# A change to a kernel

A Trainium2 kernel in raw Bass. Each change is traced through the code before it is run; then its result is given, and at the end why.

## The inputs

From the reference program:

~~~python
D_MODEL = 1024
BATCH = 1
SEQ = 256
DEPTH = 2
CHUNK = 64
N_A = DEPTH // 2
N_B = DEPTH - N_A
N_DENSE = (DEPTH + 1) // 2
N_MOE = DEPTH // 2
CONV_WIDTH = 31
HEAD_DIM = 64
N_HEADS = D_MODEL // HEAD_DIM
N_KV_HEADS = 4
GROUP = N_HEADS // N_KV_HEADS
WINDOW_CHUNKS = 2
NUM_BUCKETS = 32
MAX_DISTANCE = 128
D_FF = 2816
N_EXPERTS = 8
TOP_K = 2
D_FF_EXPERT = 3584
EPS = 1e-6
kernel_name = "yoco_conformer_swa_sink_moe"
_drawn_inputs = setup_inputs
def setup_inputs(seed: int = 0) -> dict:
    key = jax.random.key(seed)
    ks = jax.random.split(key, 32)
    f32 = jnp.float32
    def nrm(k, shape, fan_in):
        return jax.random.normal(k, shape, f32) * (fan_in ** -0.5)
    def gain(k, shape):
        return jnp.ones(shape, f32) + 0.01 * jax.random.normal(k, shape, f32)
    def small(k, shape, scale=0.01):
        return scale * jax.random.normal(k, shape, f32)
    D = D_MODEL
    return {
        "x": jax.random.normal(ks[0], (BATCH, SEQ, D), f32),
        "norm_mix_g": gain(ks[1], (DEPTH, D)),
        "norm_ffn_g": gain(ks[2], (DEPTH, D)),
        "conv_pw1_w": nrm(ks[3], (N_A, D, 2 * D), D),
        "conv_pw1_b": small(ks[4], (N_A, 2 * D)),
        "conv_dw_w": nrm(ks[5], (N_A, CONV_WIDTH, D), CONV_WIDTH),
        "conv_dw_b": small(ks[6], (N_A, D)),
        "conv_ln_g": gain(ks[7], (N_A, D)),
        "conv_ln_b": small(ks[8], (N_A, D)),
        "conv_pw2_w": nrm(ks[9], (N_A, D, D), D),
        "conv_pw2_b": small(ks[10], (N_A, D)),
        "kv_norm_g": gain(ks[11], (D,)),
        "w_k": nrm(ks[12], (D, N_KV_HEADS * HEAD_DIM), D),
        "w_v": nrm(ks[13], (D, N_KV_HEADS * HEAD_DIM), D),
        "w_q": nrm(ks[14], (N_B, D, N_HEADS * HEAD_DIM), D),
        "attn_sinks": small(ks[15], (N_B, N_HEADS), 0.5),
        "w_o": nrm(ks[16], (N_B, N_HEADS * HEAD_DIM, D), N_HEADS * HEAD_DIM),
        "rel_bias": small(ks[17], (NUM_BUCKETS, N_HEADS), 0.5),
        "ffd_w_gate": nrm(ks[18], (N_DENSE, D, D_FF), D),
        "ffd_w_up": nrm(ks[19], (N_DENSE, D, D_FF), D),
        "ffd_w_down": nrm(ks[20], (N_DENSE, D_FF, D), D_FF),
        "moe_router_w": nrm(ks[21], (N_MOE, D, N_EXPERTS), D),
        "moe_router_b": small(ks[22], (N_MOE, N_EXPERTS)),
        "moe_w_gate": nrm(ks[23], (N_MOE, N_EXPERTS, D, D_FF_EXPERT), D),
        "moe_w_up": nrm(ks[24], (N_MOE, N_EXPERTS, D, D_FF_EXPERT), D),
        "moe_w_down": nrm(ks[25], (N_MOE, N_EXPERTS, D_FF_EXPERT, D), D_FF_EXPERT),
        "final_norm_g": gain(ks[26], (D,)),
    }
def setup_inputs(seed=0):
    import zlib
    import numpy as np
    out = dict(_drawn_inputs(seed))
    spreads = {}
    factors = {'kv_norm_g': 8.0,
     'attn_sinks': 64.0,
     'final_norm_g': 31.468,
     'conv_ln_b': 2.895,
     'moe_router_b': 8.0}
    for name, (base, spread) in spreads.items():
        noise = np.random.default_rng([zlib.crc32(name.encode()), seed]).standard_normal(out[name].shape)
        drawn = base * np.exp(spread * noise) if base else spread * noise
        out[name] = __import__('jax').numpy.asarray(drawn.astype(out[name].dtype))
    for name, factor in factors.items():
        out[name] = (out[name] * factor).astype(out[name].dtype)
    return out
~~~

## The kernel

This version passes the check below. Parts that the changes do not touch are left out, as marked.

~~~python
import math
from contextlib import ExitStack
import numpy as np
import concourse.bass as bass
from concourse import mybir
P = 128
S = 256
D = 1024
TT = S // P
DC = D // P
HALF = 512
CONV = 31
CHUNK = 64
HEADS, KV_HEADS, HD = 16, 4, 64
GROUP = HEADS // KV_HEADS
BAND = 2 * CHUNK
# ... lines 17 to 30 left out
U_FFD = U_PW2 + PW2_UNITS
U_KV = U_FFD + FFD_UNITS
# ... lines 33 to 42 left out
CV_MIX0, CV_MIX1, CV_FFN0, CV_FFN1, CV_KV, CV_PW1B, CV_DWB, CV_LNG, CV_LNB, CV_ROWS = (0, 8, 16, 24, 32, 40, 56, 64, 72,
# ... lines 44 to 51 left out
def spread(ap, dim, n):
    shape = list(ap.shape)
    shape[dim] = n
    return ap.broadcast_to(shape)
# ... lines 56 to 76 left out
def trunk(nc, x, norm_mix_g, norm_ffn_g, conv_pw1_w, conv_pw1_b, conv_dw_w, conv_dw_b, conv_ln_g,
# ... lines 78 to 81 left out
    with ctx:
        def sb(name, shape, dt=F32):
            return ctx.enter_context(nc.sbuf_tensor(name, shape, dt))
        def sem(name):
            return ctx.enter_context(nc.semaphore(name))
# ... lines 87 to 101 left out
        prob = sb("prob", [P, 2, TT, GROUP, BAND])
        bias = sb("bias", [P, 2, TT, GROUP, BAND])
# ... lines 104 to 106 left out
        X = sb("X", [P, TT, D])
        R1 = sb("R1", [P, 2048])
        R2 = sb("R2", [P, DC * (S + CONV - 1)])
        R3 = sb("R3", [P, 3136])
        ident = sb("ident", [P, P])
        ones = sb("ones", [P, P])
# ... lines 113 to 117 left out
        rstd = sb("rstd", [P, 5, TT])
# ... lines 119 to 131 left out
        PB = [ctx.enter_context(nc.psum_tensor(f"bank{b}", [P, HALF], F32)) for b in range(8)]
# ... lines 133 to 135 left out
        hT = R1[:, :].rearrange("p (k s) -> p k s", k=DC)
        hTb = both[:, CHUNK:CHUNK + 2 * DC * S].rearrange("p (k a s) -> p k a s", k=DC, a=2)
        hTh, hTl = hTb[:, :, 0, :], hTb[:, :, 1, :]
# ... lines 139 to 146 left out
        vB = R1[:, 0:PE_CHUNKS * S].rearrange("p (k s) -> p k s", k=PE_CHUNKS)
        taps = prob[:, :, :, :, :].rearrange("p b t h k -> p (b t h) k")
        ln_std = R1[:, 1024:1280]
        ln_rstd = R1[:, 1280:1536]
        diag = R3[:, 2560:2816].rearrange("p (t c) -> p t c", t=TT)
# ... lines 152 to 157 left out
            return (qh[:, 0:2, :], ql[:, 0:2, :]) if i == FB - 1 else (facth, factl)
        fsil = R3[:, 0:1024].rearrange("p (b c) -> p b c", b=2)
        fact = R3[:, 1024:2048].rearrange("p (b j s) -> p b j s", b=2, j=2)
        frest = R2[:, 0:2048].rearrange("p (b a c s) -> p b a c s", b=2, a=2, c=2)
# ... lines 162 to 167 stand in the diff
        xgh = both[:, 2 * CHUNK + 2 * D:2 * CHUNK + 3 * D].rearrange("p (k s) -> p k s", k=DC)
        xgl = both[:, 2 * CHUNK + 3 * D:2 * CHUNK + 4 * D].rearrange("p (k s) -> p k s", k=DC)
        hn = prob[:, :, :, :, :].rearrange("p b t h k -> p b (t h k)")
        hnh = both[:, CHUNK:CHUNK + TT * D].rearrange("p (t d) -> p t d", t=TT)
# ... lines 172 to 208 left out
        consts = sem("consts")
        cv_T = sem("cv_T")
        cv_ready = sem("cv_ready")
        squares = sem("squares")
# ... lines 213 to 218 stand in the diff
        sig_ready = sem("sig_ready")
        glu_ready = sem("glu_ready")
        tap_act = sem("tap_act")
# ... lines 222 to 232 left out
        x_upd = sem("x_upd")
        dve = sem("dve_chain")
        fsil_ready = sem("fsil_ready")
        frest_ready = sem("frest_ready")
# ... lines 237 to 242 stand in the diff
        scores_done = sem("scores_done")
        biased = sem("biased")
        nmax_ready = sem("nmax_ready")
# ... lines 246 to 320 left out
        def product_done(eng, n, later=0):
            if n < U_FFD:
                eng.wait_ge(units_used, n + 1)
            else:
                eng.wait_ge(halves_used, later * PASS_HALVES + half_no(n, 1) + 1)
# ... lines 326 to 339 left out
        def xT_bank(k):
            return PB[4 + k // 2][:, (k % 2) * S:(k % 2 + 1) * S]
        def own_bank(g):
            return 4 + 2 * (g % 2)
# ... lines 344 to 349 left out
        def _(sp):
# ... lines 351 to 357 left out
            for t in range(TT):
                sp.dma_start(X[:, t, :], x[0, t * P:(t + 1) * P, :]).then_inc(x_in[t], 16)
# ... lines 360 to 414 left out
            sp.dma_start(gF, spread(final_norm_g.rearrange("(a d) -> a d", a=1), 0, P)).then_inc(gf_in, 16)
            for t in range(TT):
                for half in range(2):
                    cols = slice(half * HALF, (half + 1) * HALF)
                    sp.wait_ge(final_ready, 2 * t + half + 1)
                    sp.dma_start(out[0, t * P:(t + 1) * P, cols], X[:, t, cols]).then_inc(stored, 16)
            sp.wait_ge(stored, 16 * 2 * TT)
        @block.gpsimd
        def _(pool):
            pool.memset(ident[:, :], 0.0).then_inc(consts, 1)
            pool.memset(ones[:, :], 1.0 / D).then_inc(consts, 1)
            pool.memset(mhalf[:, :], -0.5).then_inc(consts, 1)
            pool.memset(eps[:, :], EPS).then_inc(consts, 1)
            pool.memset(upad[:, :, 0:CONV - 1], 0.0).then_inc(consts, 1)
            pool.wait_ge(consts, 5)
            pool.affine_select(out=ident[:, :], in_=ident[:, :], compare_op=ALU.not_equal, fill=1.0, base=0,
                               pattern=[[-1, P]], channel_multiplier=1).then_inc(consts, 1)
            def root(n, t):
                pool.wait_ge(ms_ready, TT * n + t + 1)
                pool.tensor_tensor(rstd[:, n, t:t + 1], ms[:, n, t:t + 1], mhalf[:, t:t + 1],
# ... lines 435 to 438 left out
            pool.dma_start(pw2_bias, spread(conv_pw2_b, 0, P)).then_inc(pw2b_in, 16)
            pool.dma_start(sinks[:, :], spread(attn_sinks, 0, P)).then_inc(late_in, 16)
            pool.dma_start(rb[:, :], spread(moe_router_b, 0, P)).then_inc(late_in, 16)
            pool.dma_start(rw[:, :, :], moe_router_w[0].rearrange("(k p) e -> p k e", p=P)).then_inc(router_in, 16)
            pool.dma_start(gB[:, :], spread(norm_ffn_g[1:2, :], 0, P)).then_inc(router_in, 16)
            pool.wait_ge(bias_row, 1)
            pool.dma_start(scratch, spread(small[0:HEADS, 0:DELTAS].rearrange("h (a d) -> h a d", a=1), 1, CHUNK))\
# ... lines 446 to 449 left out
            pool.memset(ones[:, :], 1.0).then_inc(consts, 1)
            for t in range(TT):
                root(2, t)
            pool.wait_ge(xT_done, 3 * 4)
            pool.iota(iota_i, pattern=[[1, S]], base=0, channel_multiplier=0).then_inc(consts, 1)
            pool.iota(slot_i[:, :], pattern=[[-P, 2]], base=0, channel_multiplier=1).then_inc(slot_count, 1)
            pool.memset(tri, 1.0).then_inc(consts, 1)
            pool.wait_ge(consts, 9)
            pool.affine_select(out=tri, in_=tri, compare_op=ALU.is_gt, fill=0.0, base=0,
                               pattern=[[1, P]], channel_multiplier=-1).then_inc(consts, 1)
            pool.memset(KT[:, 0:CHUNK], 0.0).then_inc(kv_pads, 1)
            pool.memset(VB[0:64, 0, :], 0.0).then_inc(kv_pads, 1)
            pool.wait_ge(bias_out, 16)
            def load_bias(g):
                src = bass.AP(tensor=scratch.tensor, offset=GROUP * g * CHUNK * DELTAS + CHUNK - 1,
                              ap=[[DELTAS - 1, CHUNK], [CHUNK * DELTAS, GROUP], [1, BAND]])
                for r in range(2):
                    for t in range(TT):
                        pool.dma_start(bias[64 * r:64 * r + 64, g % 2, t, :, :], src).then_inc(bias_in[g], 16)
            def cut_bias(g):
                pool.wait_ge(bias_in[g], 64)
                pool.memset(bias[0:64, g % 2, 0, :, 0:CHUNK], -1e30).then_inc(bias_cut, 1)
# ... lines 472 to 475 left out
            for g in range(KV_HEADS):
                pool.wait_ge(rden_ready, g + 1)
                for t in range(TT):
                    pool.tensor_tensor(prob[:, g % 2, t], prob[:, g % 2, t],
# ... lines 480 to 486 stand in the diff
                pool.wait_ge(x_upd, B_X + 2 * (t + 1))
                pool.tensor_tensor(hn[:, t, :], X[:, t, :], gB[:, :], ALU.mult).then_inc(hn_ready, 1)
                root(3, t)
            pool.wait_ge(gains_ready, 1)
            for t in range(TT):
                pool.tensor_scalar(first[:, t, :], first[:, t, :], g1[:, t:t + 1], None, ALU.mult)
                ins = pool.tensor_scalar(second[:, t, :], second[:, t, :], g2[:, t:t + 1], None, ALU.mult)
            ins.then_inc(gate_step, 1)
            pool.wait_ge(gate_step, 1)
            pool.tensor_tensor(comb, first, second, ALU.add).then_inc(gate_step, 1)
# ... lines 497 to 500 left out
            for t in range(TT):
                pool.tensor_scalar(hn[:, t, :], hn[:, t, :], rstd[:, 3, t:t + 1], None, ALU.mult).then_inc(hn_scaled, 1)
# ... lines 503 to 505 left out
            for t, part in enumerate((0, 1, 0)):
                pool.dma_start(sum_rows[t * P:(t + 1) * P, :], X[:, part, :]).then_inc(sums_begun, 16)
# ... lines 508 to 511 left out
            with pool.Fori(0, final) as i:
                pool.wait_ge(idx_ready, i + 1)
                pool.tensor_tensor(row_seen[:, 0:1], spare_row[:, :], spare_row[:, :], ALU.add)
                pool.tensor_copy(row_now[:, :], row_next[:, :]).then_inc(idx_moved, 1)
                pool.wait_ge(idx_ready, i + 2)
                pool.tensor_tensor(row_seen[:, 1:2], spare_row[:, :], spare_row[:, :], ALU.add)
# ... lines 518 to 521 left out
                pool.tensor_tensor(row_seen[:, 2:3], spare_row[:, :], spare_row[:, :], ALU.add)
                pool.indirect_dma_start(out=sum_rows[:, :],
                                        out_offset=bass.IndirectOffsetOnAxis(ap=row_now[:, 0:1], axis=0),
                                        in_=y_rows[:, :], in_offset=None, compute_op=ALU.add).then_inc(y_added, 16)
                pool.wait_ge(y_added, 16 * i + 16)
            for t in range(TT):
                pool.dma_start(X[:, t, :], sum_rows[t * P:(t + 1) * P, :]).then_inc(x_back[t], 16)
# ... lines 529 to 531 left out
        def _(sa):
            vectors = [(CV_MIX0, norm_mix_g.rearrange("l (k p) -> (l k) p", p=P)),
                       (CV_FFN0, norm_ffn_g.rearrange("l (k p) -> (l k) p", p=P)),
                       (CV_KV, kv_norm_g.rearrange("(k p) -> k p", p=P)),
# ... lines 536 to 541 left out
            def norm_square(n, t, junk):
                if n == 0:
                    sa.wait_ge(x_in[t], 16)
                else:
                    sa.wait_ge(x_upd, 4 * (n - 1) + 2 * (t + 1))
                sa.activation(junk[:, t * D:(t + 1) * D], X[:, t, :], ACT.Square,
# ... lines 548 to 551 left out
            def norm_out(n, dst, gain):
                for k in (0, 1, 4, 5):
                    sa.wait_ge(xT_done, 4 * n + k // 2 + 1)
                    sa.mul(dst[:, k, :], xT_bank(k), cv[:, gain + k:gain + k + 1]).then_inc(hT_act, 1)
# ... lines 556 to 559 left out
            def make_taps(some):
                for m, (c, w) in some:
                    if m >= DIAGS:
                        sa.wait_ge(tap_used, m - DIAGS + 1)
                    sa.mul(taps[:, m % DIAGS, :], ident[:, :], dw[:, c, w:w + 1]).then_inc(tap_act, 1)
            for c in range(DC):
# ... lines 566 to 573 left out
                sa.activation(sig[:, c % 2, :], PB[2 + c // 2 % 2][:, (c % 2) * S:(c % 2 + 1) * S], ACT.Sigmoid,
                              bias=cv[:, CV_PW1B + DC + c:CV_PW1B + DC + c + 1]).then_inc(sig_ready, 1)
            def taps_to(c):
                return SHARED_TAPS + CONV * (c - DVE_CHUNKS)
            def conv_out(c):
                sa.wait_ge(tap_used, taps_to(c))
                sa.activation(v_chunk(c), PB[4 + c - DVE_CHUNKS][:, 0:S], ACT.Identity,
                              bias=cv[:, CV_DWB + c:CV_DWB + c + 1]).then_inc(v_act, 1)
# ... lines 582 to 594 left out
            for t in range(TT):
                sa.wait_ge(var_done, t + 1)
                sa.activation(ln_std[:, t * P:(t + 1) * P], PB[3 - t][:, 0:P], ACT.Sqrt,
                              bias=eps[:, 0:1]).then_inc(std_ready, 1)
            sa.activation(warm[:, 1:2], eps[:, 0:1], ACT.Silu).then_inc(tables, 1)
            for t in range(TT):
                for c in range(DC):
                    sa.wait_ge(vn_ready, 2 * t + (1 if c < DVE_CHUNKS else 2))
                    sa.activation(tokens(sq[:, c, :], t), tokens(v_chunk(c), t), ACT.Silu,
                                  bias=cv[:, CV_LNB + c:CV_LNB + c + 1],
                                  scale=cv[:, CV_LNG + c:CV_LNG + c + 1]).then_inc(s_ready, 1)
            def high_parts(n, later=0):
                for h in range(2):
# ... lines 608 to 611 left out
                    sa.copy(wh[:, place(n, h), :], ring_half(n, h)).then_inc(wh_ready, 1)
            def norm_high(n, dst, gain):
                for k in range(DC):
                    sa.wait_ge(xT_done, 4 * n + k // 2 + 1)
                    sa.mul(dst[:, k, :], xT_bank(k), cv[:, gain + k:gain + k + 1]).then_inc(h_high, 1)
            def fact_high(i):
                if 0 < i < FB - 1:
                    product_done(sa, dense_at["d", i - 1])
                sa.wait_ge(fact_ready, i + 1)
                sa.copy(fact_parts(i)[0], fact[:, i % 2]).then_inc(facth_ready, 1)
            high_parts(dense_at["g", 0])
            high_parts(dense_at["u", 0])
            norm_squares(1, R1)
            norm_high(1, hTh, CV_FFN0)
            for i in range(FB):
                product_done(sa, dense_at["g", i])
                if i >= 2:
                    sa.wait_ge(fact_ready, i - 1)
                for c in range(2):
                    sa.copy(frest[:, i % 2, 0, c, :], PB[4 + c][:, S:]).then_inc(frest_ready, 1)
# ... lines 632 to 634 left out
                product_done(sa, dense_at["u", i])
                for c in range(2):
                    sa.copy(frest[:, i % 2, 1, c, :], PB[6 + c][:, S:]).then_inc(frest_ready, 1)
                if 0 < i < FB - 1:
                    high_parts(dense_at["g", i + 1])
                fact_high(i)
                if i + 1 < FB:
# ... lines 642 to 661 stand in the diff
                sa.mul(QT[:, 2 * g:2 * g + 2, :], q_bank(g)[:, :], HD ** -0.5).then_inc(q_ready, 1)
            def exps(g):
                sa.wait_ge(nmax_ready, 2 * g + 1)
                for t in range(TT):
                    for r in range(GROUP):
                        sa.activation(prob[:, g % 2, t, r, :], prob[:, g % 2, t, r, :], ACT.Exp,
                                      bias=softm[:, g, 1, t, r:r + 1], accum_out=softm[:, g, 3, t, r:r + 1])
                sa.wait_ge(nmax_ready, 2 * g + 2)
                sa.activation(softm[:, g, 4], softm[:, g, 2], ACT.Exp).then_inc(exp_done, 1)
            def probs_T(g):
                for t in range(TT):
                    sa.wait_ge(pT_done, TT * g + t + 1)
                    sa.copy(probT[:, g % 2, t], PB[own_bank(g) + t][:, :]).then_inc(pT_act, 1)
# ... lines 675 to 693 left out
            def router_in_T(t):
                sa.wait_ge(hrT_done, t + 1)
                sa.copy(tokens(hrT[:, 0:4, :], t), PB[4 + 2 * t][:, :].rearrange("p (k s) -> p k s", k=4))\
                    .then_inc(hrT_act, 1)
            def token_high(t):
                sa.wait_ge(hn_ready, t + 1)
                sa.wait_ge(rstd_ready, 3 * TT + t + 1)
                sa.mul(hnh[:, t, :], hn[:, t, :], rstd[:, 3, t:t + 1]).then_inc(hnh_ready, 1)
            norm_square(3, 0, R1)
            router_in_T(0)
            norm_square(3, 1, R1)
# ... lines 705 to 710 left out
            def take_rows():
                for half in range(2):
                    sa.wait_ge(rows_done, half + 1)
                    sa.copy(xg_rows[:, half * HALF:(half + 1) * HALF], PB[5 + half][:, :]).then_inc(rows_ready, 1)
            def take_xg(i):
                for q in range(2):
                    sa.wait_ge(gathered, 2 * i + q + 1)
                    sa.copy(xgh[:, 4 * q:4 * q + 4, :], PB[5 + q][:, :].rearrange("p (k s) -> p k s", k=4))\
# ... lines 719 to 722 left out
            def silu(i, b):
                product_done(sa, expert_at["g", b, 1], i)
                sa.activation(act, PB[0][:, :], ACT.Silu).then_inc(sil_ready, 1)
            def act_high(i, b):
                sa.wait_ge(actT_done, i * EB + (b + 1))
                sa.copy(ath[:, :, :], PB[2][:, :].rearrange("p (j s) -> p j s", j=4)).then_inc(ath_ready, 1)
            def expert_pass(i, last):
# ... lines 730 to 736 left out
                sa.copy(gate_now[:, :], slot_sums[:, 2:3]).then_inc(gate_moved, 1)
                if last:
                    sa.wait_ge(place_done, 1)
                    sa.copy(placeT[:, :], PB[7][:, 0:S]).then_inc(place_ready, 1)
# ... lines 741 to 753 left out
                product_done(sa, expert_at["d", EB - 1, 1], i)
                for half in range(2):
                    cols = slice(half * HALF, (half + 1) * HALF)
                    if last:
                        sa.mul(yh[:, cols], PB[3 + half][:, :], gate_now[:, 0:1]).then_inc(y_high, 1)
                    else:
                        sa.mul(y_rows[:, cols], PB[3 + half][:, :], gate_now[:, 0:1]).then_inc(y_ready, 1)
# ... lines 761 to 772 left out
            for t in range(TT):
                sa.wait_ge(x_final, t + 1)
                sa.activation(R1[:, t * D:(t + 1) * D], X[:, t, :], ACT.Square,
                              accum_out=ss[:, 4, t:t + 1]).then_inc(squares, 1)
        @block.tensor
        def _(pe):
# ... lines 779 to 782 left out
            def keep_busy(bank, n):
                for _ in range(n):
                    pe.matmul(PB[bank][:, 0:P], ident[:, :], ident[:, :], start=True, stop=True)
            pe.wait_ge(consts, 6)
# ... lines 787 to 792 stand in the diff
                    for k in range(DC):
                        mm = pe.matmul(xT_bank(k)[:, t * P:(t + 1) * P], X[:, t, k * P:(k + 1) * P], diag[:, t, :],
                                       start=True, stop=True)
                        if t == TT - 1 and k % 2:
                            mm.then_inc(xT_done, 1)
            def h_ready(n, k):
                pe.wait_ge(hT_dve if k // 2 % 2 else hT_act, 4 * n + k // 4 * 2 + k % 2 + 1)
            norm_T(0)
            pe.wait_ge(taps_in, 32)
            for c in range(DC):
                mm = pe.transpose(PB[3][:, 32 * c:32 * c + CONV], rows[32:32 + CONV, c * P:(c + 1) * P],
                                  ident[32:32 + CONV, 32:32 + CONV])
# ... lines 805 to 824 left out
            def add_to_mean(chunks):
                for c in chunks:
# ... lines 827 to 830 left out
                    mm = pe.matmul(PB[7][:, 0:S], ones[:, :], v_chunk(c), start=(c == 0), stop=(c == DC - 1))
# ... lines 832 to 845 left out
            for t in range(TT):
                for c in range(DC):
                    pe.wait_ge(sq_ready, 2 * t + (1 if c < DVE_CHUNKS else 2))
                    mm = pe.matmul(PB[3 - t][:, 0:P], ones[:, :], tokens(sq[:, c, :], t), start=(c == 0),
# ... lines 850 to 873 left out
            def column_product(n, banks, act_parts, ready):
                for h in range(2):
                    split_done(pe, n, h)
                    for q in range(4):
                        k = 4 * h + q
                        ready(k)
                        for c in range(2):
                            mm = three_passes(banks(c), parts(n, h, slice(q * S + c * P, q * S + (c + 1) * P)),
# ... lines 882 to 884 left out
            def row_product(n, banks, act_parts, first, last):
# ... lines 886 to 888 left out
                for h, t in order:
                    if t == 0:
                        split_done(pe, n, h)
                    for half in range(2):
                        mm = three_passes(banks(t, half)[:, :],
                                          [a[:, h, t * P:(t + 1) * P] for a in act_parts],
                                          parts(n, h, slice(half * HALF, (half + 1) * HALF)),
# ... lines 896 to 900 left out
            def wide_product(n, banks, ready):
                for h in range(2):
                    split_done(pe, n, h)
                    for q in range(4):
                        k = 4 * h + q
                        ready(k)
                        for c in range(2):
                            wide, narrow = parts(n, h, slice(q * S + c * P, q * S + (c + 1) * P))
                            pe.matmul(banks[c][:, :], wide, hTb[:, k, :, :].rearrange("p a s -> p (a s)"),
                                      start=(k == 0), stop=False)
                            mm = pe.matmul(banks[c][:, 0:S], narrow, hTh[:, k, :], start=False, stop=(k == DC - 1))
                    mm.then_inc(halves_used, 1)
            norm_T(1)
# ... lines 914 to 923 left out
            def dense_out(i):
                pe.wait_ge(factl_ready, i + 1)
                if i == 0:
                    pe.wait_ge(x_upd, A_X)
                row_product(dense_at["d", i], x_bank, fact_parts(i), i == 0, i == FB - 1)
            dense_in(0)
            for i in range(1, FB):
# ... lines 931 to 941 stand in the diff
                        split_done(pe, U_KV + 1, k // 4)
                    mm = three_passes(PB[1][:, t * S:(t + 1) * S], (tokens(hTh[:, k, :], t), tokens(hTl[:, k, :], t)),
                                      parts(U_KV + 1, k // 4, slice(k % 4 * S, (k % 4 + 1) * S)),
                                      k == 0, k == DC - 1)
            mm.then_inc(halves_used, 2)
            def query_product(g):
# ... lines 948 to 954 stand in the diff
                column_product(U_Q + g, lambda c: q_bank(g)[:, c * S:(c + 1) * S], (qh, ql), ready)
# ... lines 956 to 962 stand in the diff
                    pe.wait_ge(o_ready, g - 1)
                for t in range(TT):
                    for c in range(2):
                        for r in range(GROUP):
                            q0, a = t * P + c * CHUNK, 64 * (r % 2)
                            at = (2 * t + r // 2) * BAND
                            mm = pe.matmul(PB[own_bank(g) + r % 2][64 * c:64 * c + 64, at:at + BAND],
# ... lines 970 to 972 left out
            def values(g):
                for t in range(TT):
                    pe.wait_ge(prob_ready, TT * g + t + 1)
# ... lines 976 to 982 stand in the diff
                    pairs = probT[:, g % 2, t].rearrange("p (j r) q -> p r j q", r=2)
                    for r in range(2):
                        for c in range(2):
                            mm = pe.matmul(o[64 * r:64 * r + 64, :, c * CHUNK:(c + 1) * CHUNK],
                                           VB[:, 2 * t + c, g * HD:(g + 1) * HD],
                                           pairs[:, r, :, c * CHUNK:(c + 1) * CHUNK], start=True, stop=True)
                mm.then_inc(pv_done, 1)
# ... lines 990 to 996 stand in the diff
            query_product(0)
            query_product(1)
            scores(0)
# ... lines 1000 to 1012 left out
            for t in range(TT):
                pe.wait_ge(x_upd, B_X + 2 * (t + 1))
                for k in range(DC):
                    mm = pe.transpose(PB[4 + 2 * t + k // 4][:, k % 4 * P:(k % 4 + 1) * P], X[:, t, k * P:(k + 1) * P],
                                      ident[:, :])
# ... lines 1018 to 1030 left out
            pe.wait_ge(consts, 10)
            pe.matmul(PB[2][:, 0:E], tri, mask[:, 0, :], start=True, stop=True)
            pe.matmul(PB[2][:, E:2 * E], tri, mask[:, 1, :], start=True, stop=False)
            pe.matmul(PB[2][:, E:2 * E], ones[:, :], mask[:, 0, :], start=False, stop=True).then_inc(rank_done, 1)
            pe.matmul(PB[3][:, 0:E], ones[:, :], mask[:, 0, :], start=True, stop=False)
            pe.matmul(PB[3][:, 0:E], ones[:, :], mask[:, 1, :], start=False, stop=True).then_inc(counts_done, 1)
# ... lines 1037 to 1155 left out
        def _(ve):
# ... lines 1157 to 1167 left out
            def scale_diag(n, t):
                root_done(n, t)
                ve.tensor_scalar(diag[:, t, :], ident[:, :], rstd[:, n, t:t + 1], None, ALU.mult)\
                    .then_inc(diag_ready, 1)
            def norm_out(n, dst, gain):
                for k in (2, 3, 6, 7):
                    ve.wait_ge(xT_done, 4 * n + k // 2 + 1)
                    ve.tensor_scalar(dst[:, k, :], xT_bank(k), cv[:, gain + k:gain + k + 1], None, ALU.mult)\
                        .then_inc(hT_dve, 1)
            def add_mix(n, t):
# ... lines 1178 to 1181 left out
                for half in range(2):
                    xs = X[:, t, half * HALF:(half + 1) * HALF]
                    ve.tensor_tensor(xs, x_bank(t, half)[:, :], xs, ALU.add).then_inc(x_upd, 1)
# ... lines 1185 to 1188 left out
            ve.wait_ge(consts, 6)
# ... lines 1190 to 1199 left out
            ve.wait_ge(xT_done, 4)
            for t in range(TT):
                ve.tensor_tensor(X[:, t, :], X[:, t, :], pw2_bias, ALU.add).then_inc(x_biased, 1)
            ve.wait_ge(cv_ready, 2)
            def glu(c):
                ve.wait_ge(sig_ready, c + 1)
                ve.scalar_tensor_tensor(out=upad[:, c, CONV - 1:], in0=PB[c // 2 % 2][:, (c % 2) * S:(c % 2 + 1) * S],
                                        scalar=cv[:, CV_PW1B + c:CV_PW1B + c + 1], in1=sig[:, c % 2, :],
                                        op0=ALU.add, op1=ALU.mult).then_inc(glu_ready, 1)
# ... lines 1209 to 1245 left out
            for t in range(TT):
# ... lines 1247 to 1250 left out
                ve.tensor_tensor(tokens(vA, t), tokens(vA, t), spread(r, 1, DVE_CHUNKS), ALU.mult)\
                    .then_inc(vn_ready, 1)
                ve.tensor_tensor(tokens(vB, t), tokens(vB, t), spread(r, 1, PE_CHUNKS), ALU.mult)\
# ... lines 1254 to 1260 left out
            def norm_low(high_part, low_part, gain):
                for k in range(DC):
                    if k % 2 == 0:
                        norm_parts[0] += 2
                        ve.wait_ge(h_high, norm_parts[0])
                    ve.scalar_tensor_tensor(out=low_part[:, k, :], in0=xT_bank(k), scalar=cv[:, gain + k:gain + k + 1],
                                            in1=high_part[:, k, :].bitcast(F32), op0=ALU.mult,
                                            op1=ALU.subtract).then_inc(h_low, 1)
            ve.wait_ge(router_in, 32)
            ve.tensor_tensor(rw[:, :, :], rw[:, :, :],
                             spread(cv[:, CV_FFN1:CV_FFN1 + DC].rearrange("p (k a) -> p k a", a=1), 2, E),
                             ALU.mult).then_inc(rwg_ready, 1)
            ve.wait_ge(late_in, 32)
            ve.tensor_scalar(nsinks[:, :], sinks[:, :], -1.0, None, ALU.mult).then_inc(nsinks_ready, 1)
# ... lines 1275 to 1281 left out
            norm_low(hTh, hTl, CV_FFN0)
            for i in range(FB):
                product_done(ve, dense_at["g", i])
                for c in range(2):
                    ve.wait_ge(frest_ready, 4 * i + c + 1)
                    ins = ve.tensor_tensor(fsil[:, i % 2, c * S:(c + 1) * S], PB[4 + c][:, 0:S], frest[:, i % 2, 0, c, :],
                                           ALU.add)
                ins.then_inc(fsum_ready, 1)
                low_parts(dense_at["d", i - 1] if i else dense_at["g", 1])
                product_done(ve, dense_at["u", i])
                for c in range(2):
                    ve.wait_ge(frest_ready, 4 * i + 2 + c + 1)
                    link(ve.tensor_tensor(fact[:, i % 2, c, :], PB[6 + c][:, 0:S], frest[:, i % 2, 1, c, :], ALU.add))
                ve.wait_ge(fsil_ready, i + 1)
                ve.tensor_tensor(fact[:, i % 2].rearrange("p j s -> p (j s)"),
                                 fact[:, i % 2].rearrange("p j s -> p (j s)"), fsil[:, i % 2, :],
                                 ALU.mult).then_inc(fact_ready, 1)
# ... lines 1299 to 1302 left out
                    .then_inc(factl_ready, 1)
                if i + 1 < FB:
                    low_parts(dense_at["u", i + 1])
            low_parts(dense_at["d", FB - 1])
# ... lines 1307 to 1315 stand in the diff
                    ve.wait_ge(q_high, k + 2)
                ve.scalar_tensor_tensor(out=ql[:, k, :], in0=xT_bank(k), scalar=cv[:, CV_MIX1 + k:CV_MIX1 + k + 1],
                                        in1=qh[:, k, :].bitcast(F32), op0=ALU.mult, op1=ALU.subtract)\
# ... lines 1319 to 1331 stand in the diff
            ve.wait_ge(nsinks_ready, 1)
            ve.wait_ge(consts, 8)
            ve.wait_ge(slot_count, 1)
            link(ve.tensor_copy(slot_no[:, :], slot_i[:, :]))
            link(ve.tensor_scalar(spare_row[:, :], slot_no[:, 0:1], float(S), None, ALU.add))
            link(ve.memset(token_cols[:, :, 1:2], 1.0))
            for t in range(TT):
                link(ve.tensor_scalar(token_cols[:, t, 0:1], slot_no[:, 0:1], float(t * P - S), None, ALU.add))
            link(ve.tensor_scalar(slot_no[:, 1:2], slot_no[:, 0:1], -1.0, None, ALU.mult))
# ... lines 1341 to 1344 left out
            def softmax_front(g):
                ve.wait_ge(bias_in[g], 64)
                ve.wait_ge(bias_cut, g + 1)
                ve.wait_ge(scores_done, g + 1)
# ... lines 1349 to 1358 stand in the diff
                ve.scalar_tensor_tensor(out=softm[:, g, 1], in0=softm[:, g, 0], scalar=-1.0, in1=nsk, op0=ALU.mult,
                                        op1=ALU.min).then_inc(nmax_ready, 1)
                ve.wait_ge(nmax_ready, 2 * g + 1)
                ve.tensor_tensor(softm[:, g, 2], softm[:, g, 1], sk, ALU.add).then_inc(nmax_ready, 1)
            def softmax_sum(g):
                ve.wait_ge(exp_done, g + 1)
                link(ve.tensor_tensor(softm[:, g, 3], softm[:, g, 3], softm[:, g, 4], ALU.add))
                ve.reciprocal(softm[:, g, 5], softm[:, g, 3]).then_inc(rden_ready, 1)
            def heads_out(g):
                ve.wait_ge(pv_done, g + 1)
                o = PB[own_bank(g)][:, :].rearrange("p (t j q) -> p t j q", t=TT, j=2)
                hi = hTh[:, 2 * g:2 * g + 2, :].rearrange("p j (t q) -> p t j q", t=TT)
                lo = hTl[:, 2 * g:2 * g + 2, :].rearrange("p j (t q) -> p t j q", t=TT)
# ... lines 1372 to 1399 left out
            def token_low(t):
                ve.wait_ge(hnh_ready, t + 1)
                ve.scalar_tensor_tensor(out=hnl[:, t, :], in0=hn[:, t, :], scalar=rstd[:, 3, t:t + 1],
                                        in1=hnh[:, t, :].bitcast(F32), op0=ALU.mult,
                                        op1=ALU.subtract).then_inc(hnl_ready, 1)
            def choose(t):
                root_done(3, t)
                ve.wait_ge(logits_done, t + 1)
                link(ve.scalar_tensor_tensor(out=logit[:, t, :], in0=PB[t][:, 0:E], scalar=rstd[:, 3, t:t + 1],
                                             in1=rb[:, :], op0=ALU.mult, op1=ALU.add))
# ... lines 1410 to 1420 left out
            ve.tensor_tensor(mask, first, second, ALU.add).then_inc(mask_ready, 1)
# ... lines 1422 to 1435 left out
            ve.tensor_tensor(g2, gexp, g1, ALU.mult).then_inc(gains_ready, 1)
# ... lines 1437 to 1445 left out
            def take_rows(i):
# ... lines 1447 to 1449 left out
                ve.scalar_tensor_tensor(out=slot_sums[:, 3:4], in0=slot_sums[:, 1:2], scalar=slot_no[:, 1:2],
                                        in1=slot_sums[:, 0:1], op0=ALU.mult, op1=ALU.add).then_inc(row_step, 1)
                ve.wait_ge(row_step, 2 * i + 2)
                ve.tensor_tensor(row_next[:, :], slot_sums[:, 3:4], spare_row[:, :], ALU.add).then_inc(idx_ready, 1)
# ... lines 1454 to 1481 left out
            def gate_up(i, b):
                ve.wait_ge(sil_ready, i * EB + (b + 1))
                product_done(ve, expert_at["u", b, 1], i)
                ve.tensor_tensor(act, PB[1][:, :], act, ALU.mult).then_inc(act_ready, 1)
            def add_share(t, banks):
                ve.wait_ge(x_back[t], 16)
                for half in range(2):
                    ve.wait_ge(o_done, 2 * t + half + 1)
                    xs = X[:, t, half * HALF:(half + 1) * HALF]
                    ve.tensor_tensor(xs, PB[banks[half]][:, :], xs, ALU.add).then_inc(o_added, 1)
# ... lines 1492 to 1536 left out
            def final_scale(t, half):
                cols = slice(half * HALF, (half + 1) * HALF)
                root_done(4, t)
                ve.scalar_tensor_tensor(out=X[:, t, cols], in0=X[:, t, cols], scalar=rstd[:, 4, t:t + 1],
                                        in1=gF[:, cols], op0=ALU.mult, op1=ALU.mult).then_inc(final_ready, 1)
# ... lines 1542 to 1552 left out
    half, exact = BUCKETS // 2, BUCKETS // 4
# ... lines 1554 to 1575 left out
~~~

## The check

Each version is built for the chip and then run in the instruction-level simulator with its race detector on. The run must end, and the outputs must be finite and agree with the reference within bounds. A version can fail by a data race, a semaphore race, a deadlock, NaN or inf, wrong values, a read of memory that it has not written, or a refusal by the build. The simulator fills memory that was never written with NaN and refuses most reads of bytes that still belong to an earlier tile.

## Change 1, to the kernel above

~~~diff
--- before.py
+++ after.py
@@ -162,6 +162,7 @@
         QT = R2[:, 0:2048].rearrange("p (k s) -> p k s", k=DC)
         KT = R3[:, 0:CHUNK + KV_HEADS * S]
         KTg = KT[:, CHUNK:].rearrange("p (j a s) -> p j a s", j=2, a=2)
+        row2 = R1[:, 0:S].rearrange("p (a s) -> p a s", a=1)
         VB = R3[:, 1088:2112].rearrange("p (c d) -> p c d", c=4)
         probT = R1[:, :].rearrange("p (b t h q) -> p b t h q", b=2, t=TT, h=GROUP)
         softm = small[:, 0:192].rearrange("p (g v t h) -> p g v t h", g=KV_HEADS, v=6, t=TT)
@@ -213,6 +214,8 @@
         ms_ready = sem("ms_ready")
         rstd_ready = sem("rstd_ready")
         diag_ready = sem("diag_ready")
+        row_made = sem("row_made")
+        row_scale = sem("row_scale")
         xT_done = sem("xT_done")
         hT_act = sem("hT_act")
         hT_dve = sem("hT_dve")
@@ -237,6 +240,7 @@
         fsum_ready = sem("fsum_ready")
         fact_ready = sem("fact_ready")
         k_evicted = sem("k_evicted")
+        k_scaled = sem("k_scaled")
         v_evicted = sem("v_evicted")
         kv_pads = sem("kv_pads")
         router_in = sem("router_in")
@@ -480,7 +484,7 @@
                                        spread(softm[:, g, 5, t, :].rearrange("p (h a) -> p h a", a=1), 2, BAND),
                                        ALU.mult).then_inc(prob_ready, 1)
                 if g < 2:
-                    pool.wait_ge(biased, 2 * g + 2)
+                    pool.wait_ge(biased, 4 * g + 4)
                     load_bias(g + 2)
                     cut_bias(g + 2)
             for t in range(TT):
@@ -642,20 +646,22 @@
                     high_parts(dense_at["u", i + 1])
             high_parts(dense_at["d", FB - 1])
             high_parts(U_KV)
+            norm_high(2, hTh, CV_KV)
             norm_squares(2, R1)
-            norm_high(2, hTh, CV_KV)
             high_parts(U_KV + 1)
             for k in range(DC):
                 if k % 2 == 0:
                     sa.wait_ge(h_low, DC + k + 2)
                 sa.mul(qh[:, k, :], xT_bank(k), cv[:, CV_MIX1 + k:CV_MIX1 + k + 1]).then_inc(q_high, 1)
             high_parts(U_Q)
-            product_done(sa, U_KV)
+            sa.wait_ge(row_made, 1)
+            sa.copy(row2[:, 0, :], PB[2][:, 0:S]).then_inc(row_scale, 1)
             for a in range(2):
-                sa.copy(KTg[64 * a:64 * a + 64, :, 1, :],
-                        PB[0][64:128, :].rearrange("p (j s) -> p j s", j=2)).then_inc(k_evicted, 1)
+                sa.wait_ge(k_scaled, a + 1)
+                sa.copy(KTg[64 - 64 * a:128 - 64 * a, :, a, :], KTg[64 * a:64 * a + 64, :, a, :]).then_inc(k_evicted, 1)
             sa.wait_ge(v_evicted, 3)
-            sa.copy(VB[:, 1:4:2, :], PB[1][:, :].rearrange("p (c d) -> p c d", c=2)).then_inc(v_evicted, 1)
+            for t in range(TT):
+                sa.mul(VB[:, 2 * t + 1, :], PB[1][:, t * S:(t + 1) * S], rstd[:, 2, t:t + 1]).then_inc(v_evicted, 1)
             high_parts(U_Q + 1)
             def queries(g):
                 product_done(sa, U_Q + g)
@@ -787,6 +793,19 @@
             keep_busy(1, 17)
             pe.wait_ge(params_in, 16 * 7)
             pe.transpose(PB[0][:, 0:CV_ROWS], cvrows, ident[0:CV_ROWS, 0:CV_ROWS]).then_inc(cv_T, 1)
+            def raw_T(n, t, done):
+                for half in range(2):
+                    pe.wait_ge(x_upd, 4 * (n - 1) + 2 * t + half + 1)
+                    for k in range(4 * half, 4 * half + 4):
+                        mm = pe.transpose(xT_bank(k)[:, t * P:(t + 1) * P], X[:, t, k * P:(k + 1) * P], ident[:, :])
+                        if done is not None and k % 2:
+                            mm.then_inc(done, 1)
+            def scale_row(n):
+                pe.wait_ge(diag_ready, TT * n + TT)
+                pe.wait_ge(consts, 7)
+                for t in range(TT):
+                    mm = pe.matmul(PB[0 if n == 1 else 2][:, t * P:(t + 1) * P], ones[:, :], diag[:, t, :], start=True, stop=True)
+                mm.then_inc(row_made, 1)
             def norm_T(n):
                 for t in range(TT):
                     pe.wait_ge(diag_ready, TT * n + t + 1)
@@ -931,11 +950,13 @@
                 dense_in(i)
                 dense_out(i - 1)
             dense_out(FB - 1)
-            norm_T(2)
+            raw_T(2, 0, None)
+            raw_T(2, 1, xT_done)
             pe.wait_ge(x_upd, B_X)
             def kv_input(k):
                 pe.wait_ge(h_low, DC + k + 1)
             column_product(U_KV, lambda j: PB[0][:, j * S:(j + 1) * S], (hTh, hTl), kv_input)
+            scale_row(2)
             for t in range(TT):
                 for k in range(DC):
                     if t == 0 and k % 4 == 0:
@@ -948,7 +969,7 @@
                 if g >= 2:
                     pe.wait_ge(q_ready, g - 1)
                 elif g == 1:
-                    pe.wait_ge(k_evicted, 4)
+                    pe.wait_ge(k_evicted, 2)
                 def ready(k):
                     if g == 0:
                         pe.wait_ge(q_low, k + 1)
@@ -956,7 +977,7 @@
             def scores(g):
                 if g == 0:
                     pe.wait_ge(q_low, DC)
-                    pe.wait_ge(k_evicted, 4)
+                    pe.wait_ge(k_evicted, 2)
                     pe.wait_ge(kv_pads, 2)
                 pe.wait_ge(q_ready, g + 1)
                 if g >= 2:
@@ -976,7 +997,7 @@
                     for r in range(GROUP):
                         mm = pe.transpose(PB[own_bank(g) + t][:, r * P:(r + 1) * P], prob[:, g % 2, t, r, :], ident[:, :])
                     mm.then_inc(pT_done, 1)
-                pe.wait_ge(v_evicted, 4)
+                pe.wait_ge(v_evicted, 5)
                 for t in range(TT):
                     pe.wait_ge(pT_act, TT * g + t + 1)
                     o = PB[own_bank(g)][:, t * S:(t + 1) * S].rearrange("p (j q) -> p j q", j=2)
@@ -990,7 +1011,7 @@
             def out_product(j):
                 if j == 0:
                     pe.wait_ge(q_ready, KV_HEADS)
-                    pe.wait_ge(v_evicted, 4)
+                    pe.wait_ge(v_evicted, 5)
                 pe.wait_ge(o_ready, j + 1)
                 row_product(U_O + j, x_bank, (hTh[:, 2 * j:2 * j + 2, :], hTl[:, 2 * j:2 * j + 2, :]), j == 0,
                             j == O_UNITS - 1)
@@ -1307,9 +1328,10 @@
             low_parts(U_KV)
             for t in range(TT):
                 add_mix(2, t)
+            norm_low(hTh, hTl, CV_KV)
+            for t in range(TT):
                 mean_square(2, t)
                 scale_diag(2, t)
-            norm_low(hTh, hTl, CV_KV)
             low_parts(U_KV + 1)
             for k in range(DC):
                 if k % 2 == 0:
@@ -1319,13 +1341,15 @@
                     .then_inc(q_low, 1)
             low_parts(U_Q)
             product_done(ve, U_KV)
+            ve.wait_ge(row_scale, 1)
             for a in range(2):
-                ve.tensor_copy(KTg[64 * a:64 * a + 64, :, 0, :],
-                               PB[0][0:64, :].rearrange("p (j s) -> p j s", j=2)).then_inc(k_evicted, 1)
+                at = slice(64 * a, 64 * a + 64)
+                ve.tensor_tensor(KTg[at, :, a, :], PB[0][at, :].rearrange("p (j s) -> p j s", j=2),
+                                 spread(row2[at], 1, 2), ALU.mult).then_inc(k_scaled, 1)
             product_done(ve, U_KV + 1)
-            ve.tensor_copy(VB[64:128, 0, :], PB[1][0:64, 0:S]).then_inc(v_evicted, 1)
-            ve.tensor_copy(VB[0:64, 2, :], PB[1][64:128, 0:S]).then_inc(v_evicted, 1)
-            ve.tensor_copy(VB[64:128, 2, :], PB[1][0:64, S:2 * S]).then_inc(v_evicted, 1)
+            for out_at, b, in_at, t in ((64, 0, 0, 0), (0, 2, 64, 0), (64, 2, 0, 1)):
+                ve.tensor_scalar(VB[out_at:out_at + 64, b, :], PB[1][in_at:in_at + 64, t * S:(t + 1) * S],
+                                 rstd[in_at:in_at + 64, 2, t:t + 1], None, ALU.mult).then_inc(v_evicted, 1)
             low_parts(U_Q + 1)
             low_parts(U_Q + 2)
             ve.wait_ge(bias_out, 16)
@@ -1349,10 +1373,12 @@
                 if g >= 2:
                     ve.wait_ge(pT_done, TT * (g - 1))
                 for r in range(2):
-                    ve.tensor_tensor(prob[:, g % 2, :, r::2, :],
-                                     PB[own_bank(g) + r][:, :].rearrange("p (t h k) -> p t h k", t=TT, h=2),
-                                     bias[:, g % 2, :, r::2, :], ALU.add).then_inc(biased, 1)
-                ve.wait_ge(biased, 2 * g + 2)
+                    raw = PB[own_bank(g) + r][:, :].rearrange("p (t h k) -> p t h k", t=TT, h=2)
+                    for t in range(TT):
+                        ve.scalar_tensor_tensor(out=prob[:, g % 2, t, r::2, :], in0=raw[:, t], scalar=rstd[:, 2, t:t + 1],
+                                                in1=bias[:, g % 2, t, r::2, :], op0=ALU.mult,
+                                                op1=ALU.add).then_inc(biased, 1)
+                ve.wait_ge(biased, 4 * g + 4)
                 link(ve.tensor_reduce(softm[:, g, 0], prob[:, g % 2], AX.X, ALU.max))
                 nsk = spread(nsinks[:, GROUP * g:GROUP * g + GROUP].rearrange("p (a h) -> p a h", a=1), 1, TT)
                 sk = spread(sinks[:, GROUP * g:GROUP * g + GROUP].rearrange("p (a h) -> p a h", a=1), 1, TT)
~~~

### Trace

1. The diff, hunk by hunk.
- `row2` is a view of R1[:, 0:256]. Semaphores `row_made`, `row_scale` and `k_scaled` are added.
- Pool: the `biased` wait becomes 4g+4.
- ACT: `norm_high(2)` moves before `norm_squares(2)`. PB[2] is copied to row2, K is copied SBUF to SBUF, and V is scaled in two instructions.
- PE: `raw_T` transposes unscaled X into banks 4-7. `scale_row(2)` writes PB[2] from `ones` and `diag`. The `k_evicted` waits become 2 and the `v_evicted` waits become 5.
- DVE: `norm_low` moves before `mean_square` and `scale_diag`. K, V and scores are scaled by row2 or rstd.

2. Is the algebra the same? K and V come from unnormalised X times gain. K is scaled per key column, V per token row, and scores per query row. A score for query `t*P + c*CHUNK + i` is written at partition 64c+i, so `rstd[:, 2, t:t + 1]` names that query's token. `ones` times `diag` gives rstd[n] on every partition, provided `ones` holds 1.0. Five early memsets and the affine_select make consts 6, and the second memset of `ones` makes 7. `pe.wait_ge(consts, 7)` closes that.

3. Does raw_T start too early? For t=0, half 0 it waits x_upd 5 and reads X[:,0,0:512]; for half 1 it waits 6; for t=1 it waits 7 and 8. Each value is the `add_mix` increment for that half. Banks 4-7 were last read by the dense block. DVE finished its reads before add_mix, and it waited `frest_ready` for the ACT reads. Odd k at t=1 gives four increments, so xT_done goes from 8 to 12, which matches `4 * n + k // 2 + 1`. The transposes carry no accumulation.

4. K placement. DVE writes KTg[0:64,:,0] from PB[0][0:64] and KTg[64:128,:,1] from PB[0][64:128]. ACT then copies a=0 to partitions 64:128 and a=1 to 0:64, so all four pieces match the old layout. The ACT source is ordered by `sa.wait_ge(k_scaled, a + 1)`. The two k_evicted increments imply both k_scaled increments, so query_product(1) at 2 is past the DVE reads of PB[0]. The `tensor_tensor` takes one PSUM and one SBUF input, which is legal.

5. V placement. The loop triples give VB[64:128,0] from PB[1][0:64,0:256], VB[0:64,2] from [64:128,0:256], and VB[64:128,2] from [0:64,256:512], as before. ACT waits 3 and adds two, making 5, so the two engines do not meet on PB[1]. The scalar's partitions equal those of the input. ACT's rstd read follows DVE's root_done through v_evicted.

6. Scores. Each g adds 2 banks x 2 tokens = 4 `biased` increments: g=0 ends at 4, g=1 at 8, g=3 at 16. DVE and Pool both wait 4g+4. Output and inputs are [P, 2, 128]; raw comes from PSUM, bias and rstd from SBUF. The counts hold.

7. Lifetime of row2. The squares write R1 first. DVE takes them into ms, Pool makes rstd, DVE makes diag, PE gives row_made, and ACT writes row2. The later probT writes in R1 come after ACT's k_scaled waits, which follow the DVE reads. This is ordered.

8. Can the reordered norm deadlock? DVE: add_mix releases raw_T, then norm_low follows ACT's norm_high. ACT squares next, so mean_square, Pool `root(2, t)` and scale_diag follow. PE runs the K product on h_low and then waits diag_ready 6. Nothing in that chain needs row_scale. ACT waits row_made only after the q_high work, whose producers are earlier. No cycle appears in the printed lines.

9. Which waits relied on xT_done(2) meaning that diag had been read? Formerly norm_T(2) used `diag[:, t, :]` as an operand, so xT_done 12 proved that the last diag read was complete. Now raw_T uses `ident`, and xT_done 12 arrives before `scale_diag(2, t)` even writes. Pool has `root(2, t)`, then `pool.wait_ge(xT_done, 3 * 4)`, then writes `iota_i`, `slot_i`, `tri` and the pads.

10. What did that Pool wait protect? Pads: KT[:,0:64] is R3[0:64] and VB[0:64,0] is R3[1088:1344], over fsil and fact. Their last reads precede x_upd 8, and `root` already waits ms_ready 6, which is past x_upd 8. So for the pads xT_done 12 adds nothing. Beyond ms_ready 6, the old xT_done 12 added the PE's reads of X and diag, and the following writes are not to X. That points to `iota_i` or `tri` lying over diag (R3[2560:2816]; iota_i has S = 256 columns, exactly diag's width). Their definitions are left out, so the overlap is inferred from the wait alone.

11. Would anything else order them? After rstd(2,1), Pool passes 12 at once and runs iota. DVE meanwhile writes diag and PE reads it in scale_row. Pool waits for neither diag_ready nor row_made. If the bytes overlap, Pool's write and the diag write or read are unordered, and row2 may take integer bits as well.

12. Is PB[2] free around scale_row? x_bank's reads by DVE end at x_upd B_X, which PE waits for. After it, query_product(0) waits only the weight splits and `q_low`. ACT's q_high and high_parts(U_Q) come before its row_made wait, so PE may start q_bank(0) before `sa.copy(row2[:, 0, :], PB[2][:, 0:S])` ends. The definition of q_bank is left out. Since query_product(1) waits for K's eviction, q_bank(1) looks like bank 0, leaving q_bank(0) as 2 or 3. With 2 this is a second unordered pair; with 3 it is clean. The printed lines do not settle it.

13. Weighing. Arithmetic, counts and placement hold, and no cycle is seen. Two orderings lost their guard or never had one: Pool's scratch writes after xT_done 12 against the late diag, and the ACT read of PB[2] against query_product(0). The first ranks higher, because the old wait has no other evident purpose. Both would appear as a data race. The left-out definitions keep a pass possible, but the forecast is a data race.

Verdict before the run: it fails with a data race (chance of passing: 39 in 100).

### Result

The version passed the check. It also gave the right result on a Trainium2 chip.

## Why change 1 passed

A near version failed with a semaphore race:

~~~text
SemaphoreRace: Activation (I-1594) waits for semaphore $162 k_evicted >= 2, which can be met by DVE (I-7472) (incremented it to 2) and also by Activation (I-1592) (incremented it to 3): on hardware the wait may pass after either.
~~~

From that version to this one:

~~~diff
--- before.py
+++ after.py
@@ -241,4 +241,5 @@
         fact_ready = sem("fact_ready")
         k_evicted = sem("k_evicted")
+        k_scaled = sem("k_scaled")
         v_evicted = sem("v_evicted")
         kv_pads = sem("kv_pads")
@@ -657,5 +658,5 @@
             sa.copy(row2[:, 0, :], PB[2][:, 0:S]).then_inc(row_scale, 1)
             for a in range(2):
-                sa.wait_ge(k_evicted, a + 1)
+                sa.wait_ge(k_scaled, a + 1)
                 sa.copy(KTg[64 - 64 * a:128 - 64 * a, :, a, :], KTg[64 * a:64 * a + 64, :, a, :]).then_inc(k_evicted, 1)
             sa.wait_ge(v_evicted, 3)
@@ -969,5 +970,5 @@
                     pe.wait_ge(q_ready, g - 1)
                 elif g == 1:
-                    pe.wait_ge(k_evicted, 4)
+                    pe.wait_ge(k_evicted, 2)
                 def ready(k):
                     if g == 0:
@@ -977,5 +978,5 @@
                 if g == 0:
                     pe.wait_ge(q_low, DC)
-                    pe.wait_ge(k_evicted, 4)
+                    pe.wait_ge(k_evicted, 2)
                     pe.wait_ge(kv_pads, 2)
                 pe.wait_ge(q_ready, g + 1)
@@ -1345,5 +1346,5 @@
                 at = slice(64 * a, 64 * a + 64)
                 ve.tensor_tensor(KTg[at, :, a, :], PB[0][at, :].rearrange("p (j s) -> p j s", j=2),
-                                 spread(row2[at], 1, 2), ALU.mult).then_inc(k_evicted, 1)
+                                 spread(row2[at], 1, 2), ALU.mult).then_inc(k_scaled, 1)
             product_done(ve, U_KV + 1)
             for out_at, b, in_at, t in ((64, 0, 0, 0), (0, 2, 64, 0), (64, 2, 0, 1)):
~~~

The place where it could most easily break is the new handoff of K from DVE to ACT. DVE writes `KTg[at, :, a, :]`, and ACT then copies those bytes to the other 64 partitions. ACT is held by `sa.wait_ge(k_scaled, a + 1)`, and only DVE increments `k_scaled`, so value 2 can mean only that the second scaled half is written.

In the near version both engines incremented `k_evicted`, and ACT waited on it with `a + 1`. For a=1 the value 2 could come from DVE's second write. It could also come from DVE's first plus ACT's own first copy. The message names exactly these: DVE (I-7472) incrementing to 2, and Activation (I-1592) incrementing to 3 in the order simulated. In the other order ACT would copy the a=1 half before DVE wrote it (not run).

The rule, from the message, is that a wait must not be satisfiable by different increments. With the split, each semaphore has one incrementing engine and reaches 2. PE's `pe.wait_ge(k_evicted, 2)` then covers both ACT copies and, through ACT's waits, both DVE writes. In the starting kernel nobody waited for an intermediate count of `k_evicted`: PE waited for the full 4. `v_evicted` stays sound, since ACT adds its two only after waiting for DVE's three.

The trace in hindsight. Steps 10 and 11 went wrong, and step 13 ranked them first. Step 10 inferred that `iota_i` or `tri` lies over diag from the wait `pool.wait_ge(xT_done, 3 * 4)` and from an equal width of 256 columns. Neither shows an address. The same step had found that wait to add nothing for the pads, so a wait that looks redundant was already no evidence of an overlap. The printed views also leave room beside diag: VB ends at column 2112 of R3, diag takes 2560 to 2816, and R3 has 3136, so 448 and 320 columns are free of those views. No race was reported.

Step 12 kept its suspicion about `PB[2]` open; the pass shows no such conflict, likely because `q_bank(0)` is another bank.

Step 4 quoted the deciding line and correctly derived both DVE writes from `k_evicted` 2. It did not ask who increments each semaphore, which is what makes the wait unambiguous.

To carry over. When a change adds a handoff between two engines that both signal progress, check that every wait on an intermediate count has one possible set of increments behind it. Do not take the mere presence of an old wait as proof that two buffers overlap.
